# A change to a kernel

A Trainium2 kernel in Tile. Each change is traced through the code before it is run; then its result is given, and at the end why.

## The inputs

From the reference program:

~~~python
D_MODEL = 1024
BATCH = 1
SEQ = 1024
DEPTH = 1
N_MEM = 256
EPS = 1e-6
MLSTM_HEADS = 4
MLSTM_HEAD_DIM = D_MODEL // 4
MLSTM_WIDTH = MLSTM_HEADS * MLSTM_HEAD_DIM
QKV_BLOCK = 4
CONV_WIDTH = 4
CHUNK = 64
ATTN_HEADS = 8
ATTN_HEAD_DIM = D_MODEL // 16
ATTN_WIDTH = ATTN_HEADS * ATTN_HEAD_DIM
ROPE_DIM = ATTN_HEAD_DIM // 4
ROPE_THETA = 500000.0
DILATED_PATTERNS = ((128, 1), (512, 4), (2048, 16))
BAND_BLOCK = 128
XATTN_HEADS = 4
XATTN_HEAD_DIM = D_MODEL // 8
XATTN_WIDTH = XATTN_HEADS * XATTN_HEAD_DIM
MIX_WIDTH = MLSTM_WIDTH + ATTN_WIDTH + XATTN_WIDTH
IN_SIZES = [MLSTM_WIDTH] * 3 + [ATTN_WIDTH] * 4 + [XATTN_WIDTH] * 2
IN_WIDTH = sum(IN_SIZES)
IN_OFFSETS = [int(o) for o in np.cumsum(IN_SIZES)[:-1]]
kernel_name = "hymba_mlstm_dilated_memory_block"
_first_inputs = setup_inputs
_narrow_inputs = setup_inputs
~~~

The reference program's inputs, by name, type and shape:

~~~text
x: float32 [1, 1024, 1024]
mem: float32 [1, 256, 1024]
g_norm: float32 [1, 1024]
w_in: float32 [1, 1024, 6144]
conv_w: float32 [1, 4, 1024]
conv_b: float32 [1, 1024]
w_q_blk: float32 [1, 256, 4, 4]
w_k_blk: float32 [1, 256, 4, 4]
w_v_blk: float32 [1, 256, 4, 4]
w_gate: float32 [1, 3072, 8]
b_gate: float32 [1, 8]
g_head: float32 [1, 1024]
skip: float32 [1, 1024]
g_mem: float32 [1, 1024]
w_mem_kv: float32 [1, 1024, 1024]
w_out: float32 [1, 2048, 1024]
g_final: float32 [1024]
~~~

## The kernel

This version passes the check below. Parts that the changes do not touch are left out, as marked.

~~~python
from contextlib import ExitStack
import numpy as np
import concourse.bass as bass
import concourse.tile as tile
from concourse import mybir
from concourse._compat import with_exitstack
F32 = mybir.dt.float32
F32R = mybir.dt.float32r
AF = mybir.ActivationFunctionType
# ... lines 10 to 20 stand in the diff
EPS = 1e-6
ADD, SUB, MUL, MAX, MIN = ALU.add, ALU.subtract, ALU.mult, ALU.max, ALU.min
@with_exitstack
def hymba_kernel(ctx: ExitStack, tc: tile.TileContext, x, xt, memt, chv, w_all, w_out,
                 wbd, wgt, bgt, g_fin, c_mask, c_cos, c_sin, c_id, c_tri, c_bd,
                 out):
    nc = tc.nc
    V, S, G, PE = nc.vector, nc.scalar, nc.gpsimd, nc.tensor
    base = ctx.enter_context(tc.tile_pool(name="base", bufs=1))
    ps = ctx.enter_context(tc.tile_pool(name="ps", bufs=1, space=bass.MemoryType.PSUM))
    dr = ctx.enter_context(tc.tile_pool(name="dr", bufs=1, space=bass.MemoryType.DRAM))
    uid = [0]
    def nm(s):
        uid[0] += 1
        return f"{s}_{uid[0]}"
    def tagged(tag, shape, dt=F32, bufs=1):
        return base.tile(shape, dt, name=nm(tag), tag=tag, bufs=bufs)
    def pst(tag, bufs):
        return ps.tile([P, 512], F32, name=nm(tag), tag=tag, bufs=bufs)
    def pj():
        return pst("pj", 2)
    def s1():
        return pst("s1", 3)
    def tp():
        return pst("tp", 2)
    def po():
        return pst("po", 1)
    def g4(dt=F32):
        return tagged("g", [P, 1024], dt, 13)
    def t2k(dt=F32):
        return tagged("t2k", [P, 512], dt, 4)
    def st2(dt=F32):
        return tagged("st", [P, 512], dt, 2)
    def x4(shape, dt=F32):
        return tagged("x4", shape, dt, 3)
    def h8(dt):
        return tagged("hn", [P, 2, T], dt, 8)
    def dram(name, shape):
        return dr.tile(shape, F32, name=name, tag=name)
    def split(hi, lo, src, eng_lo=None):
        S.activation(hi, src, AF.Copy)
        (eng_lo or V).tensor_tensor(lo, src, hi.bitcast(F32), op=SUB)
    def rsqrt(r, v, shape):
        G.tensor_tensor(r, v, nhalf[:, :shape[1]], op=ALU.pow)
    ident = base.tile([P, P], F32, name="ident")
    chv_s = base.tile([P, KC, 9], F32, name="chv_s")
    zero1 = base.tile([P, 1], F32, name="zero1")
    G.memset(zero1, 0.0)
    ones = base.tile([P, 1], F32, name="ones")
    G.memset(ones, 1.0)
    rs = base.tile([P, 10], F32, name="rs")
    rsx, rsm = rs[:, 0:8], rs[:, 8:10]
    rsq = base.tile([P, 8], F32, name="rsq")
    rsh = base.tile([P, 8], F32, name="rsh")
    rsb = base.tile([P, T], F32, name="rsb")
    rsmb = tagged("P1", [P, 256])
    nhalf = base.tile([P, 10], F32, name="nhalf")
    G.memset(nhalf, -0.5)
    G_NORM, G_MEM, CW, CB, G_HEAD, SKIP = 0, 1, 2, 6, 7, 8
    def col(i, j):
        return chv_s[:, j, i:i + 1]
# ... lines 82 to 85 left out
    for sw in sws:
        G.memset(sw, 0.0)
# ... lines 88 to 91 left out
    def wload(src, first=False):
        raw = tagged("wr", [P, 1024], F32, 2)
        nc.sync.dma_start(raw, src)
        hi = tagged("wh", [P, 1024], F32R, 2)
        lo = tagged("wl", [P, 1024], F32R, 2)
        name = "first" if first else stream[state["loaded"]][0]
        with tc.high_priority(offset=150):
            split(hi, lo, raw, G if name in LO_ON_POOL else V)
        return hi, lo
# ... lines 101 to 113 left out
    def fill(n):
        for _ in range(n):
            if state["at"] < len(stream):
                step()
    def until(name):
        idx = [n for n, b in enumerate(stream) if b[0] == name][0]
        while state["at"] <= idx:
            step()
    def left(name):
        idx = [n for n, b in enumerate(stream) if b[0] == name][0]
# ... lines 124 to 126 left out
    def proj_ch(w, ah, al, c0, n, o):
        hi, lo = w
        cs = slice(c0, c0 + n)
        for k in range(KC):
            ks = slice(k * P, (k + 1) * P)
            PE.matmul(o, hi[:, ks], ah(k, cs), start=k == 0, stop=False)
            PE.matmul(o, hi[:, ks], al(k, cs), start=False, stop=False)
            PE.matmul(o, lo[:, ks], ah(k, cs), start=False, stop=k == KC - 1)
    def proj_t(ws, ah, al, tt, o):
        cs = slice(tt * P, (tt + 1) * P)
        nk = 4 * len(ws)
        for k in range(nk):
            hi, lo = ws[k // 4]
            ks = slice((k % 4) * 256, (k % 4) * 256 + 256)
            PE.matmul(o, ah(k, cs), hi[:, ks], start=k == 0, stop=False)
            PE.matmul(o, ah(k, cs), lo[:, ks], start=False, stop=False)
            PE.matmul(o, al(k, cs), hi[:, ks], start=False, stop=k == nk - 1)
    def ch_block(name, idx, done, also=None):
        def piece(half):
            def run(w):
                o = pj()
                proj_ch(w, hn_h, hn_l, half * 512, 512, o)
                done(half, o)
            return run
        def load():
            if also is not None:
                also()
            return wload(w_all[idx])
        stream.append((name, load, [piece(0), piece(1)]))
    def t_block(name, idx, done):
        banks = {}
        def part(pair, kh):
            def run(ws):
                for t2 in (2 * pair, 2 * pair + 1):
                    if kh == 0:
                        banks[t2] = pj()
                    o = banks[t2]
                    for i in range(2):
                        cs = slice((2 * t2 + i) * P, (2 * t2 + i + 1) * P)
                        oi = o[:, i * 256:(i + 1) * 256]
                        hi, lo = ws[kh]
                        for k in range(4):
                            ks = slice(k * 256, k * 256 + 256)
                            PE.matmul(oi, hn_h(4 * kh + k, cs), hi[:, ks], start=kh == 0 and k == 0 and i == 0, stop=False)
                            PE.matmul(oi, hn_h(4 * kh + k, cs), lo[:, ks], start=False, stop=False)
                            PE.matmul(oi, hn_l(4 * kh + k, cs), hi[:, ks], start=False, stop=kh == 1 and k == 3 and i == 1)
                    if kh == 1:
                        done(t2, o.rearrange("p (k c) -> p k c", k=2))
# ... lines 175 to 209 stand in the diff
            for i in range(2):
                S.activation(st[:, i, :], o[:, i, :], AF.Tanh, scale=rsh[:, 2 * t2 + i:2 * t2 + i + 1])
            r = 2 * (t2 % 2)
            nc.sync.dma_start(om_d[h][t2 // 2][:, r:r + 2, :], st)
        t_block(f"om{h}", 16 + 2 * h, done)
    def zm_block(j):
        def done(half, o):
            st = st2()
            silu2(o, st, half)
# ... lines 219 to 227 stand in the diff
        return ml[k // 4][:, (k % 4) * 256 + cs.start:(k % 4) * 256 + cs.stop]
    def kx_block(h):
        def run(w):
            o = pj()
# ... lines 232 to 238 stand in the diff
            o = pj()
# ... lines 240 to 246 stand in the diff
                V.scalar_tensor_tensor(dst[1][:, kt, :], v3[:, kt, :], r, dst[0][:, kt, :].bitcast(F32),
                                       op0=MUL, op1=SUB)
        stream.append((f"vx{c}", lambda: [wload(w_all[NB_IN + 4 + 2 * c + i]) for i in range(2)], [run]))
    def pt_split(o, n):
        th = tagged("pth", [P, 512], F32R, 2)
        tl = tagged("ptl", [P, 512], F32R, 2)
        split(th[:, :n], tl[:, :n], o[:, :n])
# ... lines 254 to 272 stand in the diff
        mx = tagged("mx", [P, 4], F32, 2)
        ls = tagged("ls", [P, 4], F32, 2)
        pr = g4()
        for i2 in range(2):
            sc = s1()
# ... lines 278 to 286 stand in the diff
            V.scalar_tensor_tensor(m2, m2, -XS, rsx[:, t0:t0 + 2], op0=MUL, op1=MUL)
            for i in range(2):
                r = 2 * i2 + i
                S.activation(pr[:, r * 256:(r + 1) * 256], sc[:, i * 256:(i + 1) * 256], AF.Exp,
                             bias=mx[:, r:r + 1], scale=rsq[:, t0 + i:t0 + i + 1], accum_out=ls[:, r:r + 1])
        V.reciprocal(ls, ls)
        for i in range(4):
            V.tensor_scalar(pr[:, i * 256:(i + 1) * 256], pr[:, i * 256:(i + 1) * 256],
                            ls[:, i:i + 1], 0.5, op0=MUL, op1=MUL)
        return pr
    def cross_values(h, half, pr):
        ov = po()
        for kt in range(2):
            o = tp()
            for i in range(4):
# ... lines 302 to 310 stand in the diff
    tabs = {}
    nsw = [0]
    def rope(o, half, scale):
        hs = slice(half * 512, half * 512 + 512)
        qf = t2k()
        S.activation(qf, o, AF.Copy, scale=scale)
        sw = sws[nsw[0] % NSW]
        nsw[0] += 1
        for b in (0, 64):
            nc.sync.dma_start(sw[b:b + 8, :], qf[b + 8:b + 16, :])
            nc.sync.dma_start(sw[b + 8:b + 16, :], qf[b:b + 8, :])
        t1, cq = t2k(), t2k()
        G.tensor_tensor(cq, qf, tabs["cos"][:, hs], op=MUL)
        G.tensor_tensor(t1, sw, tabs["sin"][:, hs], op=MUL)
        return cq, t1
    v2, q2, kh, kl, za = {}, {}, {}, {}, {}
    def va_block(c):
        def done(t2, o):
            vt = t2k().rearrange("p (k c) -> p k c", k=2)
            V.tensor_tensor(vt, o, rsx[:, 2 * t2:2 * t2 + 2].unsqueeze(2).broadcast_to([P, 2, 256]), op=MUL)
            o = vt
            for i in range(4):
                hd = 4 * c + i
                if t2 == 0:
                    v2[hd] = g4(F32R).rearrange("p (k c) -> p k c", k=8)
                vt = v2[hd][:, 2 * t2:2 * t2 + 2, :]
                a, b = (0, 64) if hd % 2 == 0 else (64, 0)
                split(vt[:, :, a:a + 64], vt[:, :, b:b + 64], o[:, :, i * 64:(i + 1) * 64])
        t_block(f"va{c}", 32 + 2 * c, done)
    def qa_block(pair):
        def done(half, o):
            hs = slice(half * 512, half * 512 + 512)
            qf, t1 = rope(o, half, 0.125)
            V.tensor_tensor(qf, qf, t1, op=ADD)
            for i, (a, b) in enumerate(((0, 64), (64, 0))):
                if half == 0:
                    q2[2 * pair + i] = g4(F32R)
                q = q2[2 * pair + i]
                split(q[a:a + 64, hs], q[b:b + 64, hs], qf[a:a + 64, :])
        ch_block(f"qa{pair}", 24 + pair, done)
    def ka_block(pair):
        def done(half, o):
            hs = slice(half * 512, half * 512 + 512)
            kf, t1 = rope(o, half, 1.0)
            G.tensor_tensor(kf, kf, t1, op=ADD)
            for i, (a, b) in enumerate(((0, 64), (64, 0))):
                hd = 2 * pair + i
                if half == 0:
                    kh[hd], kl[hd] = g4(F32R), g4(F32R)
                split(kh[hd][a:a + 64, hs], kl[hd][a:a + 64, hs], kf[a:a + 64, :])
                G.dma_start(kh[hd][b:b + 64, hs], kh[hd][a:a + 64, hs])
                G.dma_start(kl[hd][b:b + 64, hs], kl[hd][a:a + 64, hs])
        ch_block(f"ka{pair}", 28 + pair, done)
    def za_block(pair):
        def done(half, o):
            za[pair, half] = tagged("zs", [P, 512], F32, 2)
            silu2(o, za[pair, half], half)
        ch_block(f"za{pair}", 36 + pair, done)
    def att_scores(hd, half):
        prs = []
        for tt in range(4 * half, 4 * half + 4):
            n = (tt + 1) * P
            ts = slice(tt * P, (tt + 1) * P)
            pr = tagged(f"P{tt}", [P, n])
            mp = 1e38
            for c in range(0, n, 512):
                c1 = min(n, c + 512)
                sc = s1()
                wd = max(256, c1 - c)
                PE.matmul(sc[:, :wd], q2[hd][:, ts], kh[hd][:, c:c + wd], start=True, stop=False)
                PE.matmul(sc[:, :wd], q2[hd][:, ts], kl[hd][:, c:c + wd], start=False, stop=True)
                mx = tagged("mx1", [P, 1], F32, 6)
                m0 = (7 - tt) * P + c
                V.tensor_tensor_reduce(pr[:, c:c1], sc[:, :c1 - c], tabs["mask"][:, m0:m0 + c1 - c], -1.0, mp,
                                       op0=ADD, op1=MIN, accum_out=mx)
                mp = mx
            ls = tagged("ls1", [P, 1], F32, 4)
            S.activation(pr, pr, AF.Exp, bias=mx, scale=-1.0, accum_out=ls)
# ... lines 389 to 393 left out
                (G if NORM[tt] == "G" else V).tensor_scalar(pr, pr, ls, 0.5, op0=MUL, op1=MUL)
            prs.append(pr)
        return prs
    def att_values(hd, half, prs):
        ov = po()
        nkb = 4 * half + 4
        for kb in range(nkb):
# ... lines 401 to 410 left out
            th, tl = pt_split(o, n)
# ... lines 412 to 430 left out
    def lstm_weight(j, bdm, wbd_s, wgt_s):
# ... lines 432 to 437 left out
        tq, tk, tv = wt[:, 0:P], wt[:, P:2 * P], wt[:, 264:264 + P]
        wv = tagged(("P2", "P7")[par], [P, 136])
        G.tensor_copy(wt[:, 256:264], wgt_s[:, j, :])
        for i, dst in enumerate((tq, tk, tv, wv[:, :P])):
# ... lines 442 to 449 left out
        wh, wl = wq[:, :P], wq[:, P:256]
# ... lines 451 to 477 left out
    def xm_block(j):
        def done(half, o):
# ... lines 480 to 487 left out
            xm, xct = xms[j], xc[j]
# ... lines 489 to 494 left out
            th = t2k()
# ... lines 496 to 504 left out
            for s0 in (0, 2):
                sg = 4 * half + s0
                o = (po, tp)[s0 // 2]()
                for i in range(2):
                    c0 = 4 + (sg + i) * P
# ... lines 510 to 528 left out
    def gates():
# ... lines 530 to 539 left out
        for c in range(2):
            hs = slice(c * 512, c * 512 + 512)
# ... lines 542 to 546 left out
        S.activation(t0, t0, AF.Exp, scale=-1.0)
        V.tensor_scalar(t1r, t0, 1.0, None, op0=ADD)
        V.scalar_tensor_tensor(t0, t1r, -1.0, t0, op0=ADD, op1=SUB)
        S.activation(t1r, t1r, AF.Ln)
        V.tensor_tensor(t1r, t1r, t0, op=SUB)
        V.scalar_tensor_tensor(ff, ff, 0.0, t1r, op0=MIN, op1=SUB)
        V.tensor_tensor_scan(mm, ff, li, 0.0, op0=ADD, op1=MAX)
        for c in range(2):
            cs = slice(c * 512, c * 512 + 512)
# ... lines 556 to 559 left out
        V.tensor_tensor(uu, t0, mm, op=SUB)
# ... lines 561 to 565 left out
        for half in range(2):
# ... lines 567 to 572 left out
    def head_weights(u):
        h, c = u
        gcol, tri = late["gcol"], late["tri"]
        cs = slice(c * 512, c * 512 + 512)
# ... lines 577 to 589 left out
        xh, xl, qh, ql = [g4(F32R).rearrange("p (d t) -> p d t", d=2) for _ in range(4)]
# ... lines 591 to 602 left out
        for s in range(4):
# ... lines 604 to 620 left out
            wh = tagged(("pth", "P3", "P1", "P0")[s], [P, n], F32R, 2 if s == 0 else 1)
            wl = tagged(("ptl", "P2", "sw0", "sw1")[s], [P, n], F32R, 2 if s == 0 else 1)
# ... lines 623 to 625 left out
    def head_values(u, parts):
        h, c = u
        gcol = late["gcol"]
        qh, ql, vh, vl, wts = parts
# ... lines 630 to 655 left out
        for b in range(4):
# ... lines 657 to 668 left out
            for s in range(b + 1):
                wh, wl = wts[s]
# ... lines 671 to 683 left out
    def head_out(u, parts):
# ... lines 685 to 687 left out
        cs = slice(c * 512, c * 512 + 512)
# ... lines 689 to 694 left out
        V.tensor_scalar(rd, rd, 0.5, None, op0=MUL)
        V.tensor_tensor(vv, mv[:, :, 1], rd, op=MUL)
        V.tensor_tensor(vv, vv, rd, op=MUL)
        V.tensor_scalar(vv, vv, EPS, None, op0=ADD)
        rsqrt(rr, vv, [P, 4])
        V.tensor_tensor(rr, rr, rd, op=MUL)
# ... lines 701 to 703 left out
        for d in range(2):
# ... lines 705 to 712 left out
            V.scalar_tensor_tensor(sx, o, hcol(G_HEAD, j), sx, op0=MUL, op1=ADD)
            V.tensor_tensor(sx, sx, zt, op=MUL)
            nc.sync.dma_start(y_d[2 + j // 4][c][:, j % 4, :], sx)
    acc = [None] * 4
    ysp = {}
    def get_acc(i):
        acc[i] = h8(F32)
        nc.sync.dma_start(acc[i], x[2 * i * P:(2 * i + 2) * P, :].rearrange("(a p) d -> p a d", p=P))
    def y_load(g, t2, small):
        raw = tagged("wr", [P, 4, 256], F32, 2)
        nc.sync.dma_start(raw, y_d[g][t2 // 2][:, :, (t2 % 2) * 256:(t2 % 2) * 256 + 256])
        if small:
            yh, yl = [g4(F32R).rearrange("p (k t) -> p k t", k=4) for _ in range(2)]
        else:
            y2 = h8(F32R)
            yh, yl = [y2[:, i, :].rearrange("p (k t) -> p k t", k=4) for i in range(2)]
        split(yh, yl, raw, G)
        ysp[g, t2] = (lambda k, cs: yh[:, k, cs], lambda k, cs: yl[:, k, cs])
    WROW = (2, 3, 0, 1)
    def out_block(g, nq, small=False):
        def load():
            w = wload(w_out[WROW[g], nq])
            if nq == 0:
                for t2 in range(4):
                    y_load(g, t2, small or (g == 0 and t2 == 0))
                    if g == 0:
                        get_acc(t2)
            return w
        def piece(t2):
            def run(w):
                o = pj()
                for i in range(2):
                    proj_t([w], *ysp[g, t2], i, o[:, i * 256:(i + 1) * 256])
                dst = acc[t2][:, :, nq * 256:(nq + 1) * 256]
                V.tensor_tensor(dst, o.rearrange("p (a b) -> p a b", a=2), dst, op=ADD)
            return run
        stream.append((f"out{g}_{nq}", load, [piece(t2) for t2 in range(4)]))
    fin = {}
    def out_last(g):
        def load():
            gf = fin['g'] = g4()
            nc.sync.dma_start(gf, g_fin.broadcast_to([P, T]))
            ws = []
            for nq in range(4):
                if nq == 0:
                    ws.append(wload(w_out[WROW[g], nq]))
                else:
                    raw = tagged("wr", [P, 1024], F32, 2)
                    nc.sync.dma_start(raw, w_out[WROW[g], nq])
                    hi, lo = [x4([P, 1024], F32R) if nq == 1 else g4(F32R) for _ in range(2)]
                    split(hi, lo, raw)
                    ws.append((hi, lo))
                y_load(g, nq, False)
            return ws
        def piece(tt):
            def run(ws):
                out_rows(g, tt, ws, fin['g'])
            return run
        stream.append(("last", load, [piece(tt) for tt in range(8)]))
    def out_rows(g, tt, ws, gf):
        a = acc[tt // 2][:, tt % 2, :]
        parts = ((0, 1), (2, 3)) if tt < 7 else ((0, 1), (2,), (3,))
        rs = tagged("frs", [P, 1], F32, 2)
        before = EPS
        for n, part in enumerate(parts):
            o = pj()
            for i, nq in enumerate(part):
                proj_t([ws[nq]], *ysp[g, tt // 2], tt % 2, o[:, i * 256:(i + 1) * 256])
            hs = slice(part[0] * 256, (part[-1] + 1) * 256)
            w = hs.stop - hs.start
            V.tensor_tensor(a[:, hs], o[:, :w], a[:, hs], op=ADD)
            ss = tagged("fss", [P, 1], F32, 3)
            V.tensor_tensor_reduce(t2k()[:, :w], a[:, hs], a[:, hs], 1.0 / 1024, before, op0=MUL, op1=ADD, accum_out=ss)
            before = ss
            if n == 0:
                G.tensor_tensor(a[:, hs], a[:, hs], gf[:, hs], op=MUL)
        rsqrt(rs, ss, [P, 1])
        S.activation(a[:, :512], a[:, :512], AF.Copy, scale=rs)
# ... lines 791 to 800 stand in the diff
            out_block(g, nq)
    for nq in range(4):
        out_block(2, nq, small=True)
    out_last(3)
    def preload(n):
        while state["loaded"] < n:
# ... lines 807 to 869 stand in the diff
            for half in range(2):
# ... lines 871 to 877 stand in the diff
                sl = slice(k * 256, k * 256 + 256)
                g = col(G_MEM, 4 * i + k)
# ... lines 880 to 893 stand in the diff
            tabs[name] = x4([P, T])
            nc.sync.dma_start(tabs[name], src)
            if name != "mask":
# ... lines 897 to 913 stand in the diff
    cross_values(*units[-1], prev)
    lstm_gates()
    until("ka0")
    units = [(hd, half) for hd in range(8) for half in range(2)]
    prev = None
    for n, (hd, half) in enumerate(units):
        pair = hd // 2
        if n % 4 == 0 and pair > 0:
            until(f"ka{pair}")
        k = n % 4
        nf = -(-left(GOALS[pair]) // (4 - k)) if k < 3 else (1, 1, 0, 0)[pair]
        if prev is not None:
            if units[n - 1][0] % 2 == 0:
                until(f"za{units[n - 1][0] // 2}")
            att_values(*units[n - 1], prev)
        cur = att_scores(hd, half)
        fill(nf)
        prev = cur
    fill(2)
    att_values(*units[-1], prev)
    until("xm7")
    gates()
    def ahead(h):
        for name in (f"om{h}", f"zm{2 * h}", f"zm{2 * h + 1}"):
            if any(b[0] == name for b in stream):
                until(name)
    ahead(0)
    units = [(h, c) for h in range(4) for c in range(2)]
    p2 = None
    for n, u in enumerate(units):
        if u[1] == 0 and u[0] > 0:
            ahead(u[0])
        a = head_weights(u)
        fill(HEAD_FILLS[n][0])
        if p2 is not None:
            head_out(units[n - 1], p2)
        fill(HEAD_FILLS[n][1])
        p2 = head_values(u, a)
    fill(HEAD_FILLS[8][0])
    head_out(units[-1], p2)
    until("last")
def _constants():
    pos = np.arange(T, dtype=np.float32)
    inv = (np.float32(500000.0) ** (-np.arange(0, 16, 2, dtype=np.float32) / np.float32(16))).astype(np.float32)
    ang = (pos[:, None] * inv[None, :]).astype(np.float64)
    cos = np.ones((P, T), np.float32)
    sin = np.zeros((P, T), np.float32)
# ... lines 961 to 965 left out
    d = np.arange(P)[:, None] + 896 - np.arange(T)[None, :]
# ... lines 967 to 969 left out
    ident = np.eye(P, dtype=np.float32)
    tri = np.where(np.arange(P)[None, :] >= np.arange(P)[:, None], 0.0, -1e30).astype(np.float32)
    bd = (np.arange(P)[:, None] // 4 == np.arange(32)[None, :]).astype(np.float32)
    return {"c_mask": mask, "c_cos": cos, "c_sin": sin, "c_id": ident, "c_tri": tri, "c_bd": bd}
def _layout(a):
    def ch_block(w, c0):
        return w[:, c0:c0 + 128].reshape(8, 128, 128).transpose(1, 0, 2).reshape(128, 1024)
    def t_block(w, c0, half):
        return w[512 * half:512 * half + 512, c0:c0 + 256].reshape(4, 128, 256).transpose(1, 0, 2).reshape(128, 1024)
    w = a["w_in"][0]
    blocks = [ch_block(w, j * 128) for j in range(8)]
    blocks += [ch_block(w, 1024 + j * 128) for j in range(8)]
    blocks += [t_block(w, 2048 + h * 256, i) for h in range(4) for i in range(2)]
    blocks += [ch_block(w, 3072 + j * 128) for j in range(4)]
    blocks += [ch_block(w, 3584 + j * 128) for j in range(4)]
    blocks += [t_block(w, 4096 + h * 256, i) for h in range(2) for i in range(2)]
    blocks += [ch_block(w, 4608 + j * 128) for j in range(4)]
    blocks += [ch_block(w, 5120 + j * 128) for j in range(4)]
    blocks += [ch_block(w, 5632 + j * 128) for j in range(4)]
    wm = a["w_mem_kv"][0]
    blocks += [ch_block(wm, j * 128) for j in range(4)]
    blocks += [t_block(wm, 512 + h * 256, i) for h in range(2) for i in range(2)]
    w_all = np.stack(blocks)
# ... lines 993 to 1007 left out
    memt = a["mem"][0].T.reshape(2, 4, 128, 256).transpose(0, 2, 1, 3).reshape(2, 128, 1024)
# ... lines 1009 to 1012 left out
def kernel(**inputs):
# ... lines 1014 to 1019 left out
    for name in _ORDER:
        a = np.ascontiguousarray(host[name])
        arrays[f"in_{name}_dram"] = a
        args.append(nc.dram_tensor(f"in_{name}_dram", a.shape, mybir.dt.from_np(a.dtype),
# ... lines 1024 to 1029 left out
~~~

## The check

Each version is built for the chip and then run in the instruction-level simulator with its race detector on. The run must end, and the outputs must be finite and agree with the reference within bounds. A version can fail by a data race, a semaphore race, a deadlock, NaN or inf, wrong values, a read of memory that it has not written, or a refusal by the build. The simulator fills memory that was never written with NaN and refuses most reads of bytes that still belong to an earlier tile. Tile gives a tile its slot at its first write; tiles of one tag take their slots in the order in which the code first writes them, while other ready work may be reordered; a deadlock over slots is found when the kernel is built. The race detector takes semaphore waits and drains, with what follows from them, as order. Queue order serves between TensorE's matmuls and transposes, except in the row-tile case below; on another engine it does not order a compute instruction's write after an earlier compute instruction's read, whatever the distance. It also counts as data races, when nothing orders them, two engines on one PSUM bank and 32-partition quadrant, reads included; two matmuls from different row tiles of one tiling mode into one bank and quadrant; and two Pool instructions in which different Q7 cores both read or both write the same 16 partitions, the cores being counted from each operand's start partition. A wait on an engine's compute instruction covers its earlier compute instructions. Most reads of SBUF or PSUM bytes last written under another tensor's name are refused, padding included.

## Change 1, to the kernel above

~~~diff
--- before.py
+++ after.py
@@ -10,11 +10,11 @@
 ALU = mybir.AluOpType
 AX = mybir.AxisListType
 LO_ON_POOL = ("last", "om0", "om1", "out0_2", "out1_0", "out1_1", "out2_3", "qa0", "qa3", "va1", "xm3", "xm7",
-              "za1", "zm0", "zm1", "zm2", "zm4", "zm5", "zx0", "zx2")
+              "za1", "zm0", "zm1")
 NORM = "GGGGGVVV"
-CROSS_FILLS = (2, 3, 1, 3, 4, 1, 2, 2)
-HEAD_FILLS = [(4, 0), (2, 2), (2, 2), (3, 1), (3, 3), (4, 3), (3, 3), (0, 2), (2, 3)]
-GOALS = ("za1", "za2", "za3", "zm2")
+CROSS_FILLS = (1, 2, 2, 2, 2, 2, 1, 1)
+HEAD_FILLS = [(4, 0), (2, 2), (2, 2), (3, 1), (3, 3), (4, 3), (3, 2), (0, 2), (2, 3)]
+GOALS = ("za1", "za2", "za3", "om0")
 P = 128
 T = 1024
 KC = 8
@@ -175,35 +175,44 @@
             return run
         stream.append((name, lambda: [wload(w_all[idx]), wload(w_all[idx + 1])],
                        [part(0, 0), part(0, 1), part(1, 0), part(1, 1)]))
-    hnh2 = [h8(F32R) for _ in range(4)]
-    hnl2 = [h8(F32R) for _ in range(4)]
-    hnh = [hnh2[k // 2][:, k % 2, :] for k in range(KC)]
-    hnl = [hnl2[k // 2][:, k % 2, :] for k in range(KC)]
+    b2 = [None] * 4
+    b1 = [[None] * 4, [None] * 4]
+    def hn_part(i, k, cs):
+        if k >= 4:
+            return b2[k - 4][:, i, cs]
+        c = cs.start // 512
+        return b1[c][k][:, i, cs.start - 512 * c:cs.stop - 512 * c]
     def hn_h(k, cs):
-        return hnh[k][:, cs]
+        return hn_part(0, k, cs)
     def hn_l(k, cs):
-        return hnl[k][:, cs]
-    def rms(acc, acm):
+        return hn_part(1, k, cs)
+    def rms(acc, r, parts):
+        n = r.shape[-1]
         o = tp()
-        for i in range(8):
+        for i in range(n):
             PE.matmul(o[:, i:i + 1], acc[:, i * P:(i + 1) * P], ones, start=True, stop=True)
-        for i in range(2):
-            PE.matmul(o[:, 8 + i:9 + i], acm[:, i * P:(i + 1) * P], ones, start=True, stop=True)
-        V.tensor_scalar(rs, o[:, :10], 1.0 / 1024, EPS, op0=MUL, op1=ADD)
-        rsqrt(rs, rs, [P, 10])
-        for c, w, dst in ((8, 2, rsmb), (0, 4, rsb[:, :512]), (4, 4, rsb[:, 512:])):
+        V.tensor_scalar(r, o[:, :n], 1.0 / 1024, EPS, op0=MUL, op1=ADD)
+        rsqrt(r, r, [P, n])
+        for c, w, dst in parts:
             o = tp()
             for i in range(w):
-                PE.transpose(o[:, i * P:(i + 1) * P], rs[:, c + i:c + i + 1].broadcast_to([P, P]), ident)
+                PE.transpose(o[:, i * P:(i + 1) * P], r[:, c + i:c + i + 1].broadcast_to([P, P]), ident)
             S.activation(dst, o[:, :w * P], AF.Copy)
-    def silu2(o, dst, half):
-        t = t2k()
-        V.tensor_tensor(t, o, rsb[:, half * 512:half * 512 + 512], op=MUL)
+    def silu2(o, dst, half, in_sbuf=False):
+        r = rsb[:, half * 512:half * 512 + 512]
+        if in_sbuf:
+            t = o
+            G.tensor_tensor(t, o, r, op=MUL)
+        else:
+            t = t2k()
+            V.tensor_tensor(t, o, r, op=MUL)
         S.activation(dst, t, AF.Tanh, scale=0.5)
         V.scalar_tensor_tensor(dst, dst, 1.0, t, op0=ADD, op1=MUL)
     om_d = [[dram(f"om{h}_{c}", [P, 4, 256]) for c in range(2)] for h in range(4)]
     zm_d = [[dram(f"zm{j}_{c}", [P, 512]) for c in range(2)] for j in range(8)]
     y_d = [[dram(f"y{i}_{c}", [P, 4, 512]) for c in range(2)] for i in range(4)]
+    qx_d = [dram(f"qx{h}", [P, T]) for h in range(4)]
+    zx_d = [dram(f"zx{h}", [P, T]) for h in range(4)]
     def om_block(h):
         def done(t2, o):
             st = st2().rearrange("p (k c) -> p k c", k=2)
@@ -219,9 +228,12 @@
             nc.sync.dma_start(zm_d[j][half], st)
         ch_block(f"zm{j}", 8 + j, done)
     NB_IN = 48
-    mh = [g4(F32R) for _ in range(2)]
-    ml = [g4(F32R) for _ in range(2)]
-    kxh, kxl, vxh, vxl = g4(F32R), g4(F32R), g4(F32R), g4(F32R)
+    mh, ml, kv = [], [], {}
+    def mem_tiles():
+        mh.extend(g4(F32R) for _ in range(2))
+        ml.extend(g4(F32R) for _ in range(2))
+        for n in ("kxh", "kxl", "vxh", "vxl"):
+            kv[n] = g4(F32R)
     def m_h(k, cs):
         return mh[k // 4][:, (k % 4) * 256 + cs.start:(k % 4) * 256 + cs.stop]
     def m_l(k, cs):
@@ -232,7 +244,7 @@
             proj_ch(w, m_h, m_l, 0, 256, o[:, :256])
             t = t2k()[:, :256]
             V.tensor_tensor(t, o[:, :256], rsmb, op=MUL)
-            split(kxh[:, h * 256:(h + 1) * 256], kxl[:, h * 256:(h + 1) * 256], t)
+            split(kv["kxh"][:, h * 256:(h + 1) * 256], kv["kxl"][:, h * 256:(h + 1) * 256], t)
         stream.append((f"kx{h}", lambda: wload(w_all[NB_IN + h]), [run]))
     def vx_block(c):
         def run(ws):
@@ -240,7 +252,7 @@
             for kt in range(2):
                 proj_t(ws, m_h, m_l, kt, o[:, kt * 256:(kt + 1) * 256])
             v3 = o.rearrange("p (k c) -> p k c", k=2)
-            dst = [t.rearrange("p (k c) -> p k c", k=2)[:, :, c * 256:(c + 1) * 256] for t in (vxh, vxl)]
+            dst = [t.rearrange("p (k c) -> p k c", k=2)[:, :, c * 256:(c + 1) * 256] for t in (kv["vxh"], kv["vxl"])]
             for kt in range(2):
                 r = rsm[:, kt:kt + 1]
                 S.activation(dst[0][:, kt, :], v3[:, kt, :], AF.Copy, scale=r)
@@ -254,19 +266,15 @@
         return th, tl
     XS = 128.0 ** -0.5
     xq, xz = {}, {}
-    def qx_block(h):
-        def done(half, o):
-            if half == 0:
-                xq[h] = (g4(F32R), g4(F32R))
-            hs = slice(half * 512, half * 512 + 512)
-            split(xq[h][0][:, hs], xq[h][1][:, hs], o)
-        ch_block(f"qx{h}", 40 + h, done)
-    def zx_block(h):
-        def done(half, o):
-            if half == 0:
-                xz[h] = g4()
-            silu2(o, xz[h][:, half * 512:half * 512 + 512], half)
-        ch_block(f"zx{h}", 44 + h, done)
+    def cross_load(h):
+        xq[h] = (g4(F32R), g4(F32R))
+        for c in range(2):
+            hs = slice(c * 512, c * 512 + 512)
+            raw = t2k()
+            nc.sync.dma_start(raw, qx_d[h][:, hs])
+            split(xq[h][0][:, hs], xq[h][1][:, hs], raw)
+        xz[h] = g4()
+        nc.sync.dma_start(xz[h], zx_d[h])
     def cross_scores(h, half):
         qh, ql = xq[h]
         ksl = slice(h * 256, (h + 1) * 256)
@@ -278,9 +286,9 @@
             for i in range(2):
                 ts = slice((4 * half + 2 * i2 + i) * P, (4 * half + 2 * i2 + i + 1) * P)
                 oi = sc[:, i * 256:(i + 1) * 256]
-                PE.matmul(oi, qh[:, ts], kxh[:, ksl], start=True, stop=False)
-                PE.matmul(oi, qh[:, ts], kxl[:, ksl], start=False, stop=False)
-                PE.matmul(oi, ql[:, ts], kxh[:, ksl], start=False, stop=True)
+                PE.matmul(oi, qh[:, ts], kv["kxh"][:, ksl], start=True, stop=False)
+                PE.matmul(oi, qh[:, ts], kv["kxl"][:, ksl], start=False, stop=False)
+                PE.matmul(oi, ql[:, ts], kv["kxh"][:, ksl], start=False, stop=True)
             m2 = mx[:, 2 * i2:2 * i2 + 2]
             V.tensor_reduce(m2, sc.rearrange("p (a b) -> p a b", a=2), axis=AX.X, op=MAX)
             t0 = 4 * half + 2 * i2
@@ -302,9 +310,9 @@
                 PE.transpose(o[:, i * P:(i + 1) * P], pr[:, i * 256 + kt * P:i * 256 + (kt + 1) * P], ident)
             th, tl = pt_split(o, 512)
             vs = slice(kt * 512 + h * P, kt * 512 + (h + 1) * P)
-            PE.matmul(ov, vxh[:, vs], th, start=kt == 0, stop=False)
-            PE.matmul(ov, vxh[:, vs], tl, start=False, stop=False)
-            PE.matmul(ov, vxl[:, vs], th, start=False, stop=kt == 1)
+            PE.matmul(ov, kv["vxh"][:, vs], th, start=kt == 0, stop=False)
+            PE.matmul(ov, kv["vxh"][:, vs], tl, start=False, stop=False)
+            PE.matmul(ov, kv["vxl"][:, vs], th, start=False, stop=kt == 1)
         yt = t2k()
         V.tensor_tensor(yt, ov, xz[h][:, half * 512:half * 512 + 512], op=MUL)
         nc.sync.dma_start(y_d[1][half][:, h, :], yt)
@@ -791,10 +799,10 @@
         V.scalar_tensor_tensor(a[:, 512:], a[:, 512:], rs, gf[:, 512:], op0=MUL, op1=MUL)
         nc.sync.dma_start(out[tt * P:(tt + 1) * P, :], a)
     mk = {"va": va_block, "qa": qa_block, "ka": ka_block, "za": za_block, "zm": zm_block, "om": om_block,
-          "xm": xm_block, "kx": kx_block, "vx": vx_block, "qx": qx_block, "zx": zx_block}
-    for name in ("qx0 kx0 qx1 vx0 kx1 zx0 zx1 kx2 kx3 qx2 vx1 zx2 qx3 zx3 "
-                 "qa0 va0 ka0 ka1 za0 qa1 za1 va1 qa2 ka2 za2 qa3 ka3 za3 zm5 zm4 zm3 zm2 "
-                 "xm0 xm1 xm2 xm4 xm3 xm5 xm6 zm0 xm7 om0 zm1 om1 om3 om2").split():
+          "xm": xm_block, "kx": kx_block, "vx": vx_block}
+    for name in ("kx0 vx0 kx1 zm0 kx2 kx3 vx1 "
+                 "qa0 va0 ka0 ka1 za0 qa1 za1 va1 qa2 ka2 za2 qa3 ka3 za3 om0 "
+                 "xm0 xm1 xm2 xm4 xm3 xm5 xm6 xm7 zm1 om1 om3 om2").split():
         mk[name[:2]](int(name[2]))
     for g in range(2):
         for nq in range(4):
@@ -807,63 +815,75 @@
             k = state["loaded"]
             loads[k] = stream[k][1]()
             state["loaded"] += 1
+    tq = [[None] * 4 for _ in range(4)]
     def x_in():
-        ws = [[], []]
+        xs = {}
+        wraw = [tagged("wr", [P, 1024], F32, 2) for _ in range(2)]
+        wsp = [(tagged("wh", [P, 1024], F32R, 2), tagged("wl", [P, 1024], F32R, 2)), None]
+        wsp[1] = [(tagged("pth", [P, 512], F32R, 2), tagged("ptl", [P, 512], F32R, 2)) for _ in range(2)]
         def wpart(w, q):
-            if q == 0:
-                wraw.append(tagged("wr", [P, 1024], F32, 2))
             hs = slice(q * 512, q * 512 + 512)
             nc.sync.dma_start(wraw[w][:, hs], w_all[8 + 6 + w][:, hs])
+            hi, lo = (wsp[0][0][:, hs], wsp[0][1][:, hs]) if w == 0 else wsp[1][q]
+            split(hi, lo, wraw[w][:, hs])
+        def w_of(w, k):
+            q, ks = k // 4, slice((k % 4) * P, (k % 4 + 1) * P)
             if w == 0:
-                hi, lo = tagged("pth", [P, 512], F32R, 2), tagged("ptl", [P, 512], F32R, 2)
-            else:
-                hi, lo = t2k(F32R), t2k(F32R)
-            split(hi, lo, wraw[w][:, hs])
-            ws[w].append((hi, lo))
-        wraw = []
-        xs = [g4() for _ in range(KC)]
-        for k in range(KC):
-            if k == 0:
+                return [t[:, q * 512 + ks.start:q * 512 + ks.stop] for t in wsp[0]]
+            return [t[:, ks] for t in wsp[1][q]]
+        order = [0, 4, 1, 5, 2, 6, 3, 7]
+        for n, k in enumerate(order):
+            xs[k] = g4() if n < 4 or n == 5 else x4([P, T])
+            if n < 2:
                 for c in range(2):
-                    nc.sync.dma_start(xs[0][:, c * 512:c * 512 + 512], xt[0:P, c * 512:c * 512 + 512])
-                    wpart(c, 0)
+                    nc.sync.dma_start(xs[k][:, c * 512:c * 512 + 512], xt[k * P:(k + 1) * P, c * 512:c * 512 + 512])
+                    wpart(c, n)
             else:
                 nc.sync.dma_start(xs[k], xt[k * P:(k + 1) * P, :])
-            if 1 <= k < 3:
-                wpart(k - 1, 1)
-        mts = [g4() for _ in range(2)]
-        for i in range(2):
-            nc.sync.dma_start(mts[i], memt[i])
-        nc.sync.dma_start(ident, c_id)
-        preload(2)
+            if n == 3:
+                nc.sync.dma_start(ident, c_id)
+                unit_load(0)
         for _ in range(5):
             PE.matmul(tp()[:, :256], zero[:, :P], zero[:, :256], start=True, stop=True)
         banks = [[s1(), s1()], [s1(), po()]]
         acc = tagged("P7", [P, T])
-        for k in range(KC):
+        h1 = [h8(F32R) for _ in range(2)]
+        t4s = [h8(F32R) for _ in range(2)]
+        for n, k in enumerate(order):
             g = col(G_NORM, k)
-            for c0, c1 in ((0, 512), (512, 1024)) if k == 0 else ((0, 1024),):
-                V.tensor_scalar(hnh[k][:, c0:c1], xs[k][:, c0:c1], g, None, op0=MUL)
-                V.scalar_tensor_tensor(hnl[k][:, c0:c1], xs[k][:, c0:c1], g, hnh[k][:, c0:c1].bitcast(F32),
-                                       op0=MUL, op1=SUB)
-            ks = slice((k % 4) * P, (k % 4 + 1) * P)
+            x = xs[k]
+            if k < 4:
+                b1[0][k] = h1[k // 2].rearrange("p i (a b) -> p i a b", a=2)[:, k % 2]
+                b1[1][k] = g4(F32R).rearrange("p (a b) -> p a b", a=2)
+                for c in range(2):
+                    xc_ = x[:, c * 512:c * 512 + 512]
+                    S.activation(b1[c][k][:, 0, :], xc_, AF.Copy, scale=g)
+                    V.scalar_tensor_tensor(b1[c][k][:, 1, :], xc_, g, b1[c][k][:, 0, :].bitcast(F32),
+                                           op0=MUL, op1=SUB)
+            else:
+                b2[k - 4] = h8(F32R)
+                S.activation(b2[k - 4][:, 0, :], x, AF.Copy, scale=g)
+                V.scalar_tensor_tensor(b2[k - 4][:, 1, :], x, g, b2[k - 4][:, 0, :].bitcast(F32), op0=MUL, op1=SUB)
             for w in range(2):
-                hi, lo = ws[w][k // 4]
+                hi, lo = w_of(w, k)
                 for half in range(2):
                     o = banks[w][half]
                     cs = slice(half * 512, half * 512 + 512)
-                    PE.matmul(o, hi[:, ks], hnh[k][:, cs], start=k == 0, stop=False)
-                    PE.matmul(o, hi[:, ks], hnl[k][:, cs], start=False, stop=False)
-                    PE.matmul(o, lo[:, ks], hnh[k][:, cs], start=False, stop=k == KC - 1)
-            if k == 0:
-                S.activation(acc, xs[k], AF.Square)
+                    PE.matmul(o, hi, hn_h(k, cs), start=n == 0, stop=False)
+                    PE.matmul(o, hi, hn_l(k, cs), start=False, stop=False)
+                    PE.matmul(o, lo, hn_h(k, cs), start=False, stop=n == KC - 1)
+            if n == 0:
+                S.activation(acc, x, AF.Square)
             else:
-                sq = x4([P, T])
-                S.activation(sq, xs[k], AF.Square)
-                G.tensor_tensor(acc, acc, sq, op=ADD)
-        acm = mem_in(mts)
-        with tc.high_priority(offset=100):
-            rms(acc, acm)
+                for c in range(2):
+                    cs = slice(c * 512, c * 512 + 512)
+                    sq = tagged(("P4", "P5")[c], [P, 512])
+                    S.activation(sq, x[:, cs], AF.Square)
+                    G.tensor_tensor(acc[:, cs], acc[:, cs], sq, op=ADD)
+            if k >= 4:
+                t_build(k - 4, xs[k - 4], x, t4s)
+        with tc.high_priority(offset=60):
+            rms(acc, rsx, ((0, 4, rsb[:, :512]), (4, 4, rsb[:, 512:])))
         V.tensor_scalar(rsh, rsx, 0.5, None, op0=MUL)
         V.tensor_scalar(rsq, rsx, XS, None, op0=MUL)
         for w in range(2):
@@ -871,7 +891,160 @@
                 st = st2()
                 silu2(banks[w][half], st, half)
                 nc.sync.dma_start(zm_d[6 + w][half], st)
-    def mem_in(mts):
+    def t_build(k, xa, xb, t4s):
+        ga, gb = col(G_NORM, k), col(G_NORM, k + 4)
+        x11, x12, x21, x22 = xa[:, :512], xa[:, 512:], xb[:, :512], xb[:, 512:]
+        for i in range(3):
+            tq[i][k] = g4(F32R).rearrange("p (a b) -> p a b", a=2)
+        tq[3][k] = t4s[k // 2].rearrange("p i (a b) -> p i a b", a=2)[:, k % 2]
+        d, e = t2k(), t2k()
+        G.tensor_tensor(d, x12, x11, op=SUB)
+        G.tensor_scalar(e, x12, ga, None, op0=MUL)
+        t3, t2 = t2k(), t2k()
+        V.scalar_tensor_tensor(t3, x22, gb, e, op0=MUL, op1=SUB)
+        V.scalar_tensor_tensor(t2, x11, ga, t3, op0=MUL, op1=ADD)
+        t4 = tagged("zs", [P, 512], F32, 2)
+        V.scalar_tensor_tensor(t4, x21, gb, t2, op0=MUL, op1=SUB)
+        T1 = tq[0][k]
+        S.activation(T1[:, 0, :], d, AF.Copy, scale=ga)
+        V.scalar_tensor_tensor(T1[:, 1, :], d, ga, T1[:, 0, :].bitcast(F32), op0=MUL, op1=SUB)
+        split(tq[2][k][:, 0, :], tq[2][k][:, 1, :], t3, G)
+        split(tq[1][k][:, 0, :], tq[1][k][:, 1, :], t2)
+        split(tq[3][k][:, 0, :], tq[3][k][:, 1, :], t4)
+    def b12_again():
+        h2 = [h8(F32R) for _ in range(2)]
+        for k in range(4):
+            raw = t2k()
+            nc.sync.dma_start(raw, xt[k * P:(k + 1) * P, 512:])
+            g = col(G_NORM, k)
+            d = b1[1][k] = h2[k // 2].rearrange("p i (a b) -> p i a b", a=2)[:, k % 2]
+            S.activation(d[:, 0, :], raw, AF.Copy, scale=g)
+            V.scalar_tensor_tensor(d[:, 1, :], raw, g, d[:, 0, :].bitcast(F32), op0=MUL, op1=SUB)
+    def zm_done(j):
+        def done(half, o, in_sbuf):
+            st = st2()
+            silu2(o, st, half, in_sbuf)
+            nc.sync.dma_start(zm_d[j][half], st)
+        return done
+    def zx_done(h):
+        def done(half, o, in_sbuf):
+            st = st2()
+            silu2(o, st, half, in_sbuf)
+            nc.sync.dma_start(zx_d[h][:, half * 512:half * 512 + 512], st)
+        return done
+    def qx_done(h):
+        def done(half, o, in_sbuf):
+            if not in_sbuf:
+                st = st2()
+                S.activation(st, o, AF.Copy)
+                o = st
+            nc.sync.dma_start(qx_d[h][:, half * 512:half * 512 + 512], o)
+        return done
+    units = [((40, qx_done(0)), (44, zx_done(0))), ((10, zm_done(2)), (11, zm_done(3))),
+             ((41, qx_done(1)), (45, zx_done(1))), ((12, zm_done(4)), (13, zm_done(5))),
+             ((42, qx_done(2)), (46, zx_done(2))), ((43, qx_done(3)), (47, zx_done(3)))]
+    raws, sums, wps, keep = {}, {}, {}, {}
+    def unit_load(u):
+        raws[u] = []
+        for i in range(2):
+            raw = tagged("wr", [P, 1024], F32, 2) if u % 2 == 0 else x4([P, 1024])
+            nc.sync.dma_start(raw, w_all[units[u][i][0]])
+            raws[u].append(raw)
+    def unit_sums(u):
+        (ra, rb) = raws[u]
+        a11, a12, a21, a22 = ra[:, :512], ra[:, 512:], rb[:, :512], rb[:, 512:]
+        s1_, s2_, s3_ = [tagged(t, [P, 512]) for t in ("P3", ("P4", "P6")[u % 2], "P5")]
+        s4_ = tagged("zs", [P, 512], F32, 2)
+        G.tensor_tensor(s1_, a21, a22, op=ADD)
+        G.tensor_tensor(s2_, s1_, a11, op=SUB)
+        G.tensor_tensor(s3_, a11, a21, op=SUB)
+        G.tensor_tensor(s4_, a12, s2_, op=SUB)
+        sums[u] = {1: a11, 2: a12, 4: a22, 5: s1_, 6: s2_, 7: s3_, 3: s4_}
+    nwp = [0]
+    def unit_split(u, p):
+        t = tagged(("wh", "wl")[nwp[0] % 2], [P, 1024], F32R, 2)
+        nwp[0] += 1
+        split(t[:, :512], t[:, 512:], sums[u][p])
+        wps[u, p] = t
+    def product(u, p, o, first):
+        t = wps.pop((u, p))
+        h0, h1_ = slice(0, 512), slice(512, 1024)
+        rhs = {1: lambda i, k: hn_part(i, k, h0), 2: lambda i, k: hn_part(i, k + 4, h0),
+               3: lambda i, k: hn_part(i, k + 4, h1_), 4: lambda i, k: tq[3][k][:, i, :],
+               5: lambda i, k: tq[0][k][:, i, :], 6: lambda i, k: tq[1][k][:, i, :],
+               7: lambda i, k: tq[2][k][:, i, :]}[p]
+        for k in range(4):
+            hi, lo = t[:, k * P:(k + 1) * P], t[:, 512 + k * P:512 + (k + 1) * P]
+            PE.matmul(o, hi, rhs(0, k), start=first and k == 0, stop=False, skip_group_check=True)
+            PE.matmul(o, hi, rhs(1, k), start=False, stop=False, skip_group_check=True)
+            PE.matmul(o, lo, rhs(0, k), start=False, stop=k == 3, skip_group_check=True)
+    def unit_step(u, p):
+        m = keep.setdefault(u, {})
+        (_, done1), (_, done2) = units[u]
+        early = u == 0
+        if p == 1:
+            m["a"] = pj()
+            product(u, 1, m["a"], True)
+            m["p1"] = tagged("ptl", [P, 512], F32, 2)
+            S.activation(m["p1"], m["a"], AF.Copy)
+        elif p == 2:
+            product(u, 2, m["a"], False)
+            done1(0, m["a"], False)
+        elif p == 6:
+            m["b"] = s1()
+            product(u, 6, m["b"], True)
+            m["u2"] = tagged("pth", [P, 512], F32, 2)
+            V.tensor_tensor(m["u2"], m["b"], m["p1"], op=ADD)
+        elif p == 5:
+            m["c"] = s1()
+            product(u, 5, m["c"], True)
+            m["u4"] = tagged("ptl", [P, 512], F32, 2)
+            V.tensor_tensor(m["u4"], m["c"], m["u2"], op=ADD)
+            if early:
+                t = t2k()
+                V.tensor_tensor(t, m["u4"], m["p3"], op=ADD)
+                done1(1, t, True)
+        elif p == 7:
+            product(u, 7, m["b"], True)
+            t = t2k()
+            V.tensor_tensor(t, m["b"], m["u4"], op=ADD)
+            done2(1, t, True)
+        elif p == 3:
+            if early:
+                o = pj()
+                product(u, 3, o, True)
+                m["p3"] = tagged("pth", [P, 512], F32, 2)
+                S.activation(m["p3"], o, AF.Copy)
+            else:
+                product(u, 3, m["c"], False)
+                t = t2k()
+                V.tensor_tensor(t, m["c"], m["u2"], op=ADD)
+                done1(1, t, True)
+        else:
+            product(u, 4, m["b"], False)
+            t = t2k()
+            V.tensor_tensor(t, m["b"], m["u2"], op=ADD)
+            done2(0, t, True)
+    def pairs():
+        seq = []
+        for u in range(len(units)):
+            seq += [(u, p) for p in ((1, 3, 2, 6, 5, 7, 4) if u == 0 else (1, 6, 2, 5, 7, 3, 4))]
+        unit_sums(0)
+        ahead = 3
+        for n in range(ahead):
+            unit_split(*seq[n])
+        for n, (u, p) in enumerate(seq):
+            if n % 7 == 1 and u + 1 < len(units):
+                unit_load(u + 1)
+            if n % 7 == 3 and u + 1 < len(units):
+                unit_sums(u + 1)
+            if n + ahead < len(seq):
+                unit_split(*seq[n + ahead])
+            unit_step(u, p)
+    def mem_in():
+        mts = [g4() for _ in range(2)]
+        for i in range(2):
+            nc.sync.dma_start(mts[i], memt[i])
         sq = [x4([P, T]) for _ in range(2)]
         for i in range(2):
             for k in range(4):
@@ -880,14 +1053,17 @@
                 S.activation(mh[i][:, sl], mts[i][:, sl], AF.Copy, scale=g)
                 V.scalar_tensor_tensor(ml[i][:, sl], mts[i][:, sl], g, mh[i][:, sl].bitcast(F32), op0=MUL, op1=SUB)
             S.activation(sq[i], mts[i], AF.Square)
-        with tc.high_priority(offset=100):
-            V.tensor_tensor(sq[0], sq[0], sq[1], op=ADD)
-            V.tensor_tensor(sq[0][:, :512], sq[0][:, :512], sq[0][:, 512:], op=ADD)
-            V.tensor_tensor(sq[0][:, :256], sq[0][:, :256], sq[0][:, 256:512], op=ADD)
-        return sq[0]
+        V.tensor_tensor(sq[0], sq[0], sq[1], op=ADD)
+        V.tensor_tensor(sq[0][:, :512], sq[0][:, :512], sq[0][:, 512:], op=ADD)
+        V.tensor_tensor(sq[0][:, :256], sq[0][:, :256], sq[0][:, 256:512], op=ADD)
+        rms(sq[0], rsm, ((0, 2, rsmb),))
     nc.sync.dma_start(chv_s, chv)
     V.tensor_scalar(chv_s[:, :, 2:9], chv_s[:, :, 2:9], 0.5, None, op0=MUL)
     x_in()
+    pairs()
+    mem_tiles()
+    mem_in()
+    b12_again()
     lw = lstm_weights()
     def tables():
         for name, src in (("mask", c_mask), ("cos", c_cos), ("sin", c_sin)):
@@ -897,17 +1073,16 @@
                 G.tensor_tensor(tabs[name], tabs[name], rsb, op=MUL)
     prev = None
     units = [(h, half) for h in range(4) for half in range(2)]
-    until("qx1")
     for n, (h, half) in enumerate(units):
+        if half == 0:
+            cross_load(h)
         if prev is not None:
             ph = units[n - 1][0]
             until(f"vx{ph // 2}")
-            until(f"zx{ph}")
             cross_values(*units[n - 1], prev)
         until(f"kx{h}")
-        until(f"qx{h}")
         prev = cross_scores(h, half)
-        if n == 6:
+        if n == 1:
             tables()
         lw[n]()
         fill(CROSS_FILLS[n])
~~~

### Trace

1. Hunks in order.
 - Constants: `CROSS_FILLS` becomes `(1, 2, 2, 2, 2, 2, 1, 1)`; one head fill, the last goal and the Pool names change.
 - `hn` tiles become `b1`, `b2` behind `hn_part`; `rms` takes parts; `silu2` gains an SBUF form; DRAM `qx_d`, `zx_d` are new.
 - Memory tiles are made later in `mem_tiles` (tag `g`).
 - `qx_block` and `zx_block` go; `cross_load` makes three `g` tiles per head from DRAM.
 - The stream starts `kx0 vx0 kx1 zm0 kx2 kx3 vx1 qa0 va0 ka0`.
 - `x_in` is rewritten (tags `g`, `x4`, `wr`, `wh`, `wl`, `pth`, `ptl`, `P4`, `P5`, `hn`).
 - New `t_build`, `units`, `product`, `unit_step`, `pairs`: seven products for each two blocks (tags `P3` to `P6`, `zs`, banks `pj`, `s1`).
 - The cross loop calls `cross_load` at each `half == 0`; `tables()` moves to n=1.

2. Algebra of the seven products. `s1_`=A21+A22, `s2_`=S1-A11, `s3_`=A11-A21, `s4_`=A12-S2. `t_build` gives T1=B12-B11, T3=B22-B12, T2=T3+B11, and `t4`=B21-T2, the negated T4. Output 11 is P1+P2, held in bank `a`. `u2`=P1+P6 and `u4`=u2+P5. Product 7 restarts bank `b`, and P7+u4 is output 22. Product 4 adds to P7, and with `u2` that is output 21. Product 3 adds to P5 in `c`, and with `u2` that is output 12. All four are right, signs included.

3. Does adding to a bank after it was read lose the first sum? Product 2 uses `start=False` on bank `a`, whose bits product 1 set over all 512 columns. The Trainium skill's page on PSUM says a matmul without the first flag accumulates where the bit is set, and that a synchronised mid-group read is allowed. The bank stays held by its tile, so nobody clears it between.

4. Slots of `hn` (8): `h1` 2, `t4s` 2, `b2` 4, in all 8. `b12_again` wants 2; `t4s` was last read by product 4 of unit 5, traced in `pairs()` before it. Fits.

5. Slots of `wh`/`wl` (2 each) in `pairs`. Split n+3 is traced before product n, so tiles n to n+3 are live, four in four slots; tile n+4 follows product n. `raws` of unit u+1 reuse the tag of u-1, whose last split comes at n=7u-4, before the load at n=7u+1. `P3` of unit u is last read by the split at n=7u and `P5` by the one at 7u+1, before `unit_sums(u+1)` at 7u+3. For unit 0 the product-7 split is at n=2, also earlier. No cycle there.

6. Slots of `g` (13) in `x_in`. `xs` for k=0,4,1,5,6 take 5. n=0 adds `b1[1][0]` (6), n=1 three `tq` (9), n=2 `b1[1][1]` (10), n=3 three `tq` (13). By then xs 0, 4, 1, 5 and `b1[1][0..1]` have had their last readers traced: six free. n=4 takes one, n=5 three; xs 6 and `b1[1][2]` return; n=6 takes one, n=7 three, leaving none before `b1[1][3]` returns. It fits, with 12 `tq` live; `b1[1]` is not read by any product in `pairs`.

7. New DRAM names: `cross_load` reads `qx_d[h]` and `zx_d[h]`. `qx_done` and `zx_done` write both halves, by `done1(0)`/`done1(1)` and `done2(1)`/`done2(0)`, for h=0..3 through units 0, 2, 4, 5. Every byte has a writer first.

8. Position of the stream in the cross loop. The step body is left out; a step is taken as one piece, as `left`/`fill` arithmetic suggests (a step of a whole block would only run further ahead). Cumulative pieces: kx0=1, vx0=2, kx1=3, zm0=4-5, kx2=6, kx3=7, vx1=8, qa0=9-10, va0 = 11-14. n=0: `until("kx0")` 1, fill 1 → 2. n=1 → 4. n=2 → 6. n=3 → 8. n=4 → 10. n=5 → 12. After n=0 no `until` adds a step, since each named block is already past.

9. Thus before n=6, `qa0` has written `q2[0]`, `q2[1]` (both `g4`, both made at half 0), and piece 12 is `part(0, 1)`, whose `done(0, ...)` writes `v2[0..3]`, four more `g4`.

10. `g` counted at earlier trips. n=2, `cross_load(1)`: mh, ml 4, kv 4, xz0, pr 1 = 10, plus 3 = 13, exactly full; `cross_values(0,1)` then frees two and the next `pr` has a slot. At n=4: kv 4, xz1, pr, then 3 = 9, since vx1 ended the use of mh and ml. Both pass.

11. n=6. Live before it: kv 4, q2 2, v2 4, xz2 1, pr(2,1) 1 = 12. `cross_load(3)` asks for three: the first takes slot 13, the second waits. Can `cross_values(2,1)`, traced later, run? It needs `tp`, `po`, `pth`, `ptl` and one `t2k`; the two `raw` tiles hold two of four. It runs, and frees xz2 and pr(2,1). Then xq3 hi and lo and xz3 stand: 4+2+4+2+1 = 13.

12. Next `cross_scores(3,0)` executes `pr = g4()`, a 14th tile. Who could free one? `kxh`, `kxl` and xq3 are read by `cross_scores(3,1)`, whose second `sc` needs an `s1` bank, and all three are held by `sc` tiles whose `Exp` waits for this `pr` or the next. `vxh`, `vxl`, xz3 are read by `cross_values(3,·)`, which read this `pr` or the next. `q2[0..1]` are read by `att_scores`, which needs `kh`, `kl`: `g` tiles first written later in tag order. `v2` is read by `att_values`, behind the same scores. Every holder waits on the blocked tile.

13. Is this also true of the earlier schedule? There the fills (with the `qx`, `zx` blocks in the stream) reach only `va0`'s first part at n=7, before any `done`; kv 4, xq3 2, xz3 1, q2 2, pr 2 = 11. So the count agrees with the passing version and differs only by `v2` arriving early.

14. Weighing: the products, banks, DRAM relays and the other tags checked hold. The `g` tag needs 14 slots of 13 at n=6 whatever order the ready work takes, and the slot allocator would find the cycle at build, before anything runs. The forecast is a deadlock over `g` slots; the residual doubt is in the unseen step body.

Verdict before the run: it deadlocks (chance of passing: 8 in 100).

### Result

The version deadlocked.

~~~text
DeadlockException: Deadlock detected!
Tile x4_1289_6006 (needed by I-6007, InstMemset from kernel.py::494) is waiting for a slot of tag 'x4' of pool 'base' (bufs=3); all of that tag's slots are held by x4_319_1709, x4_320_1711, x4_321_1714.
Tile hn_1687_8172 (needed by I-8173, InstDMACopy from kernel.py::728) is waiting for a slot of tag 'hn' of pool 'base' (bufs=8); all of that tag's slots are held by hn_269_1459, hn_270_1460, hn_32_218, hn_33_219, hn_37_240, hn_51_305, hn_65_370, hn_79_435.
Tile wvg_1381_6435 (needed by I-6436, InstDMACopy from kernel.py::476) is waiting for a slot of tag 'wvg' of pool 'base' (bufs=4); all of that tag's slots are held by wvg_1155_5426, wvg_1282_5971, wvg_1333_6185, wvg_1357_6308.
Tile g_477_2575 (needed by I-2585, InstActivation from kernel.py::298) is waiting for a slot of tag 'g' of pool 'base' (bufs=13); all of that tag's slots are held by g_259_1419, g_260_1420, g_261_1421, g_262_1422, g_428_2281, g_429_2284, g_457_2487, g_458_2490, g_459_2493, g_460_2496, g_462_2533, g_463_2534, g_466_2543.
Tile s1_498_2715 (needed by I-2716, InstMatmult from kernel.py::289) is waiting for a slot of tag 's1' of pool 'ps' (bufs=3); all of that tag's slots are held by s1_478_2576, s1_479_2587, s1_497_2704.
Tile pj_518_2864 (needed by I-2865, InstMatmult from kernel.py::132) is waiting for a slot of tag 'pj' of pool 'ps' (bufs=2); all of that tag's slots are held by pj_484_2623, pj_485_2648.
Tile wh_547_2998 (needed by I-3000, InstActivation from kernel.py::61) is waiting for a slot of tag 'wh' of pool 'base' (bufs=2); all of that tag's slots are held by wh_452_2407, wh_516_2860.
Tile wr_607_3260 (needed by I-3261, InstDMACopy from kernel.py::94) is waiting for a slot of tag 'wr' of pool 'base' (bufs=2); all of that tag's slots are held by wr_546_2996, wr_561_3094.
If the tiles on a line above must be live at the same time, raise bufs= for their tag or give some of them another tag.
[cut]
~~~

## Trying a fix

Steps 11 and 12 found this. `g_477_2575` is `pr` of `cross_scores(3,0)`. Of the 13 holders, `g_259` to `g_262` are kv, 428 and 429 `q2`, 457 to 460 `v2`, and 462, 463, 466 head 3. `CROSS_FILLS` must keep piece 12 behind the last `pr`, at n=7.

~~~diff
--- before.py
+++ after.py
@@ -13,5 +13,5 @@
               "za1", "zm0", "zm1")
 NORM = "GGGGGVVV"
-CROSS_FILLS = (1, 2, 2, 2, 2, 2, 1, 1)
+CROSS_FILLS = (1, 2, 2, 2, 1, 1, 0, 1)
 HEAD_FILLS = [(4, 0), (2, 2), (2, 2), (3, 1), (3, 3), (4, 3), (3, 2), (0, 2), (2, 3)]
 GOALS = ("za1", "za2", "za3", "om0")
~~~

The pieces run to 9 after n=4, 10 after n=5 and n=6, and 11 after n=7, so no `v2` exists in the cross loop. At the last two `pr` tiles `g` needs at most 4+2+1+2+2 = 11. The loop ends at the first part of `va0`, both `pj` banks held, as in the passing version. The later `g` sequence is the old one. The risk lies in the attention and head phases, which the deadlock hid, including left-out lines. Chance of passing: 77 in 100.

The patched version passed the check.

The run confirms that later `v2` tiles end the deadlock and that the rest passes; it was not run on a chip. It cures the fault by schedule. "must keep piece 12 behind" is too strong: a two-piece block such as `za0` ahead of `qa0` would, by count, also do. The counts rest on the left-out `step`. Given up are three filler pieces in the cross loop, 10 instead of 13; the products and relays stay.

## Why change 1 failed

The deciding rule, its first half given with the check: tiles of one tag are first written in code order, and a slot is free again only after its tile's last use. A new `g` tile can therefore wait on work traced before it or on ready work that needs no later `g` tile, but not on a reader that sits behind it. Before the change the longer stream, with the `qx` and `zx` blocks in it, kept va0's first `done` out of the cross loop, so every `g` tile of the cross loop came before `v2` in code order.

On a chip. The build stops while the instructions are being ordered, so no program exists and nothing reaches a chip.

The trace in hindsight. The forecast was right, and steps 8 to 12 decided it. Step 2 is false for unit 0: "Product 3 adds to P5 in `c`"; there `early` sends it to its own `pj` bank and adds `p3` to `u4`, with the same sum. Step 5 has a slip for unit 0 too: product 5 is fifth in that unit's order, so `P3` is last read by the split at n=1, not at n=7u=0; that is still before `unit_sums(1)` at n=3, so its conclusion holds. The 11 of step 13 holds. Step 8 rested on the left-out `step` body; the holders settle that doubt, since `v2` was made before `xq[3]`. Steps 3 and 7 are borne out by the patched version, which keeps those lines. No second fault showed.

To carry over. When a change shortens a work stream or alters its fill counts, recount which piece each trip reaches and add the tiles those pieces make to the live tiles of the shared tag, trip by trip, against its `bufs`.
